# A change to a kernel

A Trainium2 kernel in raw Bass. Each change is traced through the code before it is run; then its result is given, and at the end why.

## The inputs

From the reference program:

~~~python
D_MODEL = 1024
BATCH = 1
SEQ = 256
DEPTH = 4
CTX_LEN = 256
GRID_W = 64
N_MIXERS = 3
WIDTH = D_MODEL
POOL_WINDOWS = (2, 4, 8, 16)
N_POOL_GROUPS = 4
POOL_GROUP = WIDTH // N_POOL_GROUPS
HEAD_DIM = 64
N_HEADS = WIDTH // HEAD_DIM
WIN_ROWS_MAX = 8
WIN_COLS = 16
CONV_WIDTH = 3
EPS = 1e-6
N_POOL_LAYERS = (DEPTH + 2) // 3
N_NA_LAYERS = (DEPTH + 1) // 3
N_CONV_LAYERS = DEPTH // 3
DEPTH_2 = 2
CHUNK = 64
D_HEAD = 64
QBLOCK = 128
ROPE_THETA = 10000.0
A_HEADS = 4
A_DV = 2 * D_HEAD
B_HEADS = 8
B_LOOKBACK = 8
B_BAND = (B_LOOKBACK + 1) * CHUNK
B_MAX_REL = 256
B_REL_SIZE = CHUNK + B_MAX_REL
C_HEADS = 4
C_DV = 2 * D_HEAD
N_BRANCH = 3
D_FF = 2816
A_QK = A_HEADS * 2 * D_HEAD
A_V = A_HEADS * A_DV
B_QKV = B_HEADS * D_HEAD
C_QK = C_HEADS * D_HEAD
C_V = C_HEADS * C_DV
SPLITS = (A_QK, A_QK, A_V, B_QKV, B_QKV, B_QKV, C_QK, C_QK, C_V, C_V, N_BRANCH * D_MODEL)
IN_COLS = sum(SPLITS)
_drawn_inputs = setup_inputs
def setup_inputs(seed=0):
    out = dict(first_inputs(seed))
    for name, value in second_inputs(seed + 1).items():
        if name != "x":
            out[name + "_2"] = value
    return out
def setup_inputs(seed=0):
    import zlib
    import numpy as np
    out = dict(_drawn_inputs(seed))
    spreads = {}
    factors = {'norm_g': 2.746,
     'na_rpb': 8.0,
     'conv_db': 8.0,
     'ffn1_norm_2': 3.905,
     'a_q_norm_2': 7.157,
     'a_k_norm_2': 6.998,
     'a_lambda_k1_2': 3.426,
     'a_subln_2': 13.165,
     'b_q_norm_2': 8.0,
     'b_k_norm_2': 8.0,
     'c_out_norm_2': 6.845,
     'ffn2_norm_2': 3.981,
     'b_rel_bias_2': 3.465}
    for name, (base, spread) in spreads.items():
        noise = np.random.default_rng([zlib.crc32(name.encode()), seed]).standard_normal(out[name].shape)
        drawn = base * np.exp(spread * noise) if base else spread * noise
        out[name] = __import__('jax').numpy.asarray(drawn.astype(out[name].dtype))
    for name, factor in factors.items():
        out[name] = (out[name] * factor).astype(out[name].dtype)
    return out
~~~

## The kernel

This version passes the check below. Parts that the changes do not touch are left out, as marked.

~~~python
from contextlib import ExitStack
import concourse.bass as bass
from concourse import mybir
F32 = mybir.dt.float32
F32R = mybir.dt.float32r
ALU = mybir.AluOpType
ACT = mybir.ActivationFunctionType
AX = mybir.AxisListType
P = 128
D = 1024
SEQ = 256
NT = SEQ // P
# ... lines 13 to 15 left out
HD = 64
# ... lines 17 to 21 left out
FF = 2816
FF_PAIRS, FF_REST = 5, 256
IN_COLS = 7680
# ... lines 25 to 45 left out
NA_COLS, NA_CTX, CTX_RES = 4096, 8192, 12288
# ... lines 47 to 49 left out
POOL_REACH = max(POOL_WINDOWS) // 2
ZT, ZT_ROW, CONV_Y = 8192, SEQ + 2, 8192 + 8 * (SEQ + 2)
NA_ROW = 7680
NA_ORDER = (0, 4, 5, 2, 3, 1, 6, 7)
# ... lines 54 to 59 stand in the diff
CV_ORDER = (2, 4, 3, 5, 0, 6, 1, 7)
CV_Z_BANK, CV_P_BANK = (4, 6, 4, 6), (6, 7, 6, 7)
CV_TAP_BANK = 5
MIX_ORDER = (1, 0, 4, 3, 2, 5, 6, 7, 8, 9, 10, 11, 12, 13, 14)
# ... lines 64 to 72 left out
PLAN = [("p0_in", 16, 4), ("p0_grp", 2, 0), ("p0_out", 8, 2), ("na_in", 32, 8), ("na_out", 8, 2),
# ... lines 74 to 87 left out
class Signal:
    def __init__(self, sem, name, marks):
        self.sem, self.name, self.n, self.marks = sem, name, 0, marks
    def one(self, what):
        self.n += 1
        self.marks[self.name, what] = self.n
        return 1
    def count(self, what):
        return self.marks.get((self.name, what), 1)
def on(base, step, i):
    return base if i is None else i * step + base
def free(ap, dims, at=0):
    return bass.AP(ap.tensor, ap.offset + at, [list(ap.ap[0])] + [list(d) for d in dims])
# ... lines 101 to 106 stand in the diff
            return ctx.enter_context(nc.sbuf_tensor(name, shape, dt))
        def sem(name):
            return ctx.enter_context(nc.semaphore(name))
# ... lines 110 to 115 left out
        proj = sb("proj", [P, NT * IN_COLS])
        bias = sb("bias", [P, 3072])
        pt = sb("pt", [P, 2048])
# ... lines 119 to 126 left out
        rope = sb("rope", [P, 2, NT, HD])
        head_gain = sb("head_gain", [P, 2, HD])
# ... lines 129 to 138 left out
        proj_r = nc.alloc_sbuf_tensor_at("proj_r", [P, NT * IN_COLS], F32R, offset=nc.lookup_mloc(proj).addr)
        ps = ctx.enter_context(nc.psum_tensor("ps", [P, 8, 512], F32))
        raw_in = [sem(f"raw_in{s}") for s in range(SLOTS)]
        ada_in = [[sem(f"ada_in{u}{k}") for k in range(4)] for u in range(2)]
        ada_used, ada_turned, ada_read = sem("ada_used"), sem("ada_turned"), sem("ada_read")
        ada_part, ada_totalled = sem("ada_part"), sem("ada_totalled")
        hi_done = sem("hi_done")
        lo_done = sem("lo_done")
        group_used = sem("group_used")
        acc_free = [sem("acc_free0"), sem("acc_free1")]
        param_in, x_in, ctx_in, const_in = sem("param_in"), sem("x_in"), sem("ctx_in"), sem("const_in")
        bias_in = [sem("bias_in0"), sem("bias_in1")]
        scratch_in, rel_in = sem("scratch_in"), sem("rel_in")
        gate_kept, gate_in = sem("gate_kept"), [sem("gate_in0"), sem("gate_in1")]
        bias_masked = sem("bias_masked")
# ... lines 154 to 159 stand in the diff
        def reads(b, i=None):
            return on(b // 2 + 2, 1, i)
        def ada_place(a):
# ... lines 163 to 165 left out
        def ada_slot(k, a):
            if ada_place(a):
                return proj[:, 8192 + k * 1024:8192 + (k + 1) * 1024]
            return (pt[:, 0:1024], pt[:, 1024:2048], bias[:, 2048:3072], free(proj[:, 0:1], [[1, 1024]], 14336))[k]
        def ada_sum(a, c, dims, at=0):
            return free(full[:, 0:1], dims, (c if conditions(a) > 1 else a % 2) * 512 + at)
# ... lines 172 to 178 left out
        def qk_lo(chunk, rows, at, n):
            o, _ = qk_lo_at(chunk)
            return proj_r[rows, o + at:o + at + n]
# ... lines 182 to 188 left out
        def keys_low(hp):
            return free(proj_r[:, 0:1], [[2 * SEQ, 2], [1, SEQ]], qk_lo_at(key_chunk(hp))[0])
        def keys_bank(hp):
# ... lines 192 to 198 stand in the diff
        def mix_rows_of(i, dims, c=0, at=0):
            return free(full[:, 0:1], dims, (i % 2) * 768 + c * 384 + at)
        def turn_bank(key, t, u):
# ... lines 202 to 221 left out
        def pool_rows(where, streams, c0, n, t0, width, step=1):
            base, at = {"h": (proj[:, 0:1], 0), "two": (qt[:, 0:1, 0:1], 16 * SEQ), "four": (full[:, 0:1], 1024)}[where]
# ... lines 224 to 229 left out
        def pool_gate(f, streams, n=512):
            return free(proj[:, 0:1], [[1, n]], POOL_GATE + f * SEQ * streams)
# ... lines 232 to 249 left out
        def head_rope(m, half=None):
            at, n = ((0, HD) if half is None else (NT * HD + half * 32, 32))
            return free(qt[:, 0:1, 0:1], [[HD, NT], [0, 8], [1, n]], 20 * SEQ + m * 256 + at)
        def plain_rope(half=None):
            at, n = ((0, HD) if half is None else (NT * HD + half * 32, 32))
# ... lines 255 to 266 left out
        def _(sp):
            sent = [0]
            def send(src, dst_shape, i=None):
                g = sent[0]
                slot, prev = g % SLOTS, g - SLOTS
                if prev >= 0:
                    sp.wait_ge(group_used, on(prev + 1, 8, i))
                dst = free(raw[:, slot, 0:1], dst_shape)
                sp.dma_start(dst, src).then_inc(raw_in[slot], 16)
                sent[0] += 1
            def ada_weights(a, some=range(4)):
                v = I["ada_w"][ADA_ORDER[a] // ADA_COLS].rearrange("(c p) n -> p c n", p=P)
                for k in some:
                    before = a - 2 if a <= ADA_PAIRED else a - 1
                    if before >= 0:
                        sp.wait_ge(ada_used, 4 * before + k + 1)
# ... lines 283 to 291 left out
            def narrow(w, blocks, nw, stage=None, prev=None, order=None):
# ... lines 293 to 298 left out
                if stage:
                    for g in range(4 * blocks):
# ... lines 301 to 307 left out
                        if g == 7 and prev:
                            for nb in range(2):
                                x_made(sp, prev, 1, nb)
                            if prev == "p0_out":
                                sp.wait_ge(scratch_in, 16)
# ... lines 313 to 337 left out
            def send_table(dst, src):
                sp.dma_start(dst, src).then_inc(table_in, 16)
            def tables_of(l, part):
                if part == 0:
                    for k, name in enumerate(("a_q_norm_2", "a_k_norm_2")):
                        send_table(head_gain[:, k, :], bass.AP(I[name].tensor, l * HD, [[0, P], [1, HD]]))
                    for k, name in enumerate(("b_q_norm_2", "b_k_norm_2")):
                        for p in (0, HD):
                            send_table(mix_cols[p:p + HD, k:k + 1], bass.AP(I[name].tensor, l * HD, [[1, HD], [1, 1]]))
                if part == 1:
                    for h in range(4):
                        send_table(mix_cols[:, 2 + h:3 + h], bass.AP(I["c_out_norm_2"].tensor, l * 512 + h * P, [[1, P], [1, 1]]))
                    send_table(mix_cols[:, 6:7], bass.AP(I["a_subln_2"].tensor, l * 128, [[1, P], [1, 1]]))
                    if l == 0:
                        sp.wait_ge(rel_in, 16 * 2 * LAYERS)
                    send_table(free(bias[:, 0:1], [[P, 8], [1, P]], 0), bass.AP(rel_rows.tensor, l * P * REL_PITCH + 256,
                                                                            [[REL_PITCH - 1, P], [REL_HEAD, 8], [1, P]]))
                if part == 2:
                    for k, name in enumerate(("a_lambda_q1_2", "a_lambda_k1_2", "a_lambda_q2_2", "a_lambda_k2_2")):
                        send_table(free(qt[:, 0:1, 0:1], [[1, HD]], 22 * SEQ + k * HD), bass.AP(I[name].tensor, l * HD, [[0, P], [1, HD]]))
                    send_table(free(bias[:, 0:1], [[SEQ, 8], [1, SEQ]], 1024), bass.AP(rel_rows.tensor, l * P * REL_PITCH + 128,
                                                                              [[REL_PITCH - 1, P], [REL_HEAD, 8], [1, SEQ]]))
            def keep_rel(l):
                for o, n in ((0, REL_ROW), (REL_ROW, REL_PITCH - REL_ROW)):
                    sp.dma_start(rel_rows[l, :, o:o + n], bass.AP(I["rel"].tensor, l * REL_ROW, [[0, P], [1, n]])).then_inc(rel_in, 16)
            def keep_gates(l):
                sp.wait_ge(dve_done, dve_s.count(("gate_cols", l)))
                for j in range(4):
                    sp.dma_start(bass.AP(gate_scratch.tensor, 2 * D * l + 32 * j, [[P, 2 * KC], [1, 32]]),
                                 gate_cols[32 * j + 16:32 * j + 32, :]).then_inc(gate_kept, 16)
            def gate_rows(l, slots, free_at):
                sp.wait_ge(gate_kept, gates_kept(l))
                sp.wait_ge(ada_used, free_at)
                for s, (where, o) in enumerate(slots):
                    sp.dma_start(free(where[:, 0:1], [[P, KC], [1, P]], o),
                                 bass.AP(gate_scratch.tensor, 2 * D * l + P * s, [[0, P], [2 * P, KC], [1, P]])).then_inc(gate_in[s], 16)
            def pool_weights(j, stage, prev=None):
# ... lines 375 to 380 left out
                gate_rows(3 * j, ((pt, 0), (pt, D))[:2 - j], 4 * max(ADA_AT[stage].values()) + 2)
            ada_weights(0)
            ada_weights(1, (0, 1))
            sp.wait_ge(param_in, 16 * PARAMS)
# ... lines 385 to 387 left out
            for j in range(8):
                if j < 6:
                    sp.wait_ge(dve_done, dve_s.count(("na_l", 2 * j + 1)))
                    load_bias(j + 2)
# ... lines 392 to 397 stand in the diff
            wide(I["conv_w_out"][0], 8)
            gate_rows(2, ((pt, 0),), 4 * max(ADA_AT["cv_in"].values()) + 1)
            pool_weights(1, "p3_in", "cv_out")
# ... lines 401 to 423 left out
            for t, nb in ((0, 0), (0, 1), (1, 0)):
                half = slice(nb * 512, (nb + 1) * 512)
                x_made(sp, last_sum, t, nb)
                sp.dma_start(tile_rows[:, t, half], x_res[:, t, half]).then_inc(out_done, 16)
            quarter = slice(512, 768)
            sp.wait_ge(dve_done, dve_s.count(("last_quarter", 0)))
            sp.dma_start(tile_rows[:, 1, quarter], x_res[:, 1, quarter]).then_inc(out_done, 16)
            sp.wait_ge(out_done, 80)
        @block.gpsimd
        def _(pool):
# ... lines 434 to 438 left out
            def masked(hp):
                pool.wait_ge(bias_in[hp % 2], 128 * (hp // 2 + 1))
                both = free(bias[:, 0:1], [[SEQ, 4], [1, SEQ]], (hp % 2) * 1024)
# ... lines 442 to 459 left out
        def _(act):
            parts = [0]
            def split(n, i=None):
                for _ in range(n):
# ... lines 464 to 468 left out
                    act.activation(w_hi[:, g % SLOTS, :], raw[:, g % SLOTS, :],
                                   ACT.Copy).then_inc(hi_done, 1)
# ... lines 471 to 506 left out
            def rows_normed(key, t):
                act.wait_ge(dve_done, dve_s.count(("rinv", key, t)))
                act.activation(pj(t * D, D, D, t=0), stream(t), ACT.Copy, scale=rstat[:, t:t + 1]).then_inc(act_done, act_s.one(("xn", key, t)))
# ... lines 510 to 512 left out
            def gained(key, t, u, l):
                n = KC // units_of(t)
                act.wait_ge(pe_done, pe_s.count(("tp", key, t, u)))
                for f in range(u * n, (u + 1) * n):
                    v = ps[:, turn_bank(key, t, u), (f % n) * P:(f % n + 1) * P]
                    last = act.activation(v, v, ACT.Identity, scale=gains[:, l, t // 2, f:f + 1],
                                          bias=mods[:, 24 * l + f, t // 2:t // 2 + 1])
                last.then_inc(act_done, act_s.one(("full", key, t, u)))
            def high_of_tile(key, t, prev=None, half=None, some=None, by_act=()):
                n = KC // units_of(t)
                for u in some or (range(units_of(t)) if half is None else units_of_half(t, half)):
# ... lines 524 to 528 left out
                    act.activation(xt_hi[t // 2][:, u * n:(u + 1) * n, (t % 2) * P:(t % 2 + 1) * P],
                                   ps[:, turn_bank(key, t, u), 0:n * P].rearrange("p (c n) -> p c n", c=n),
                                   ACT.Copy).then_inc(act_done, act_s.one(("xhi", key, t, u)))
# ... lines 532 to 571 left out
            def pool_layer(name, j, streams):
                g, b = G0[name + "_in"], B0[name + "_in"]
                def pooled_high(k):
                    if k < 2:
                        act.wait_ge(dve_done, dve_s.count(("pooled", name, k)))
                        act.wait_ge(group_used, g + 12 + k + 1)
                        act.activation(pooled_out(k, streams), pooled_rows(k, streams),
                                       ACT.Copy).then_inc(act_done, act_s.one(("xhi", name + "d", 0, k)))
                        return
                    for s in range(streams):
                        act.wait_ge(pe_done, pe_s.count(("tp", name + "d", s, k)))
                        act.wait_ge(group_used, g + 12 + k + 1)
                        act.activation(xt_hi[s][:, 2 * k:2 * k + 2, :], ps[:, pooled_bank(streams, k, s), :].rearrange("p (c n) -> p c n", c=2),
                                       ACT.Copy).then_inc(act_done, act_s.one(("xhi", name + "d", s, k)))
# ... lines 586 to 640 left out
            def na_high(k):
                act.wait_ge(pe_done, pe_s.count(("tp", "naq", 0, k)))
                act.activation(qk_hi[:, 2 * k:2 * k + 2, :], ps[:, NA_TURN_BANK[k], :].rearrange("p (c n) -> p c n", c=2),
                               ACT.Copy, scale=0.125).then_inc(act_done, act_s.one(("qk_hi", "na", k)))
            def na_keys_high(n):
                act.wait_ge(group_used, G0["na_in"] + 4 * n + 4)
                for hp in range(4 * n - 12, 4 * n - 8):
                    act.activation(keys_high(hp), ps[:, keys_bank(hp), :].rearrange("p (s n) -> p s n", s=2),
                                   ACT.Copy).then_inc(act_done, act_s.one(("keys", hp)))
            def na_z_high(k):
                act.wait_ge(dve_done, dve_s.count(("na_z", k)))
                act.wait_ge(group_used, end_of("na_in") + 1)
                act.activation(xt_hi[0][:, 2 * k:2 * k + 2, :], ps[:, NA_Z_BANK[k], :].rearrange("p (c n) -> p c n", c=2),
                               ACT.Copy).then_inc(act_done, act_s.one(("xhi", "naz", 0, k)))
# ... lines 655 to 659 left out
            def na_layer():
# ... lines 661 to 663 left out
                na_keys_high(3)
                split(2)
                na_keys_high(4)
# ... lines 667 to 676 stand in the diff
                    if 1 <= i <= NA_UNITS:
                        u = i - 1
                        act.wait_ge(dve_done, dve_s.count(("na_m", u)))
                        for c in range(2):
                            e = na_rows_of(u, [[1, 512]], c * 512)
# ... lines 682 to 698 stand in the diff
                            split(1)
                    if 1 <= i <= len(NA_LATE):
                        na_high(NA_LATE[i - 1])
# ... lines 702 to 704 left out
                for t in range(NT):
                    for h in range(4):
                        v = pj(4 * D - SEQ + h * HD, HD, NA_COLS, t=t)
                        r = NA_INV + 24 + 4 * t + h
                        last = act.activation(v, v, ACT.Copy, scale=rstat[:, r:r + 1])
# ... lines 710 to 713 left out
            def conv_layer():
                g, b = G0["cv_in"], B0["cv_in"]
                def high_of_p(k):
                    act.wait_ge(dve_done, dve_s.count(("full", "cvp", 0, k)))
                    act.activation(xt_hi[1][:, 2 * k:2 * k + 2, :], ps[:, CV_P_BANK[k], :].rearrange("p (c n) -> p c n", c=2),
                                   ACT.Copy).then_inc(act_done, act_s.one(("xhi", "cvp", 0, k)))
# ... lines 720 to 733 left out
            def ffn(name, l):
# ... lines 735 to 737 left out
                def pair(n, i=None, ahead=0):
                    split(4 - ahead, i)
                    act.wait_ge(group_used, on(g + 8 * n + 3 + 1, 8, i))
                    rows = pj(0, FF, FF)[:, :, bass.ds(on(n * 512, 512, i), 512)]
                    if late:
                        for t in range(NT):
                            last = act.activation(rows[:, t], ps[:, 2 * (b % 2) + t, :], ACT.Silu, scale=rstat[:, t:t + 1])
                    else:
                        last = act.activation(rows, ps[:, 2 * (b % 2):2 * (b % 2) + 2, :], ACT.Silu)
# ... lines 747 to 749 left out
                def high_of_hidden(j):
# ... lines 751 to 755 left out
                    act.activation(xt_hi[hidden_buffer(j)][:, 2 * (j % 4):2 * (j % 4) + 2, :], ps[:, 4 + j % 4, :].rearrange(
                        "p (c n) -> p c n", c=2), ACT.Copy).then_inc(act_done, act_s.one(("xhi", key, 0, j)))
# ... lines 758 to 779 left out
            def mix(l):
# ... lines 781 to 790 left out
                def root(n):
                    act.wait_ge(dve_done, dve_s.count(("hss", l, n)))
                    c = MIX_STAT[n]
                    act.activation(rstat[:, c:c + 16], stat[:, c:c + 16], ACT.Sqrt, bias=eps[:],
                                   scale=1.0 / HD).then_inc(act_done, act_s.one(("hrms", l, n)))
                def turned(k):
                    act.wait_ge(pe_done, pe_s.count(("tp", f"q{l}", 0, k)))
                    chunk = MIX_TURNS[k][1]
                    act.activation(qt[:, chunk:chunk + 2, :], ps[:, 4 + k % 2, :].rearrange("p (c n) -> p c n", c=2),
                                   ACT.Copy, scale=0.125 if k >= 2 else 1.0).then_inc(act_done, act_s.one(("qt", l, k)))
# ... lines 801 to 811 left out
                def probabilities(i):
# ... lines 813 to 815 left out
                    act.activation(pt[:, (i % 2) * 768:(i % 2) * 768 + 384], ps[:, 6, 0:384],
                                   ACT.Copy).then_inc(act_done, act_s.one(("apt0", l, i)))
# ... lines 818 to 831 left out
                def b_high(i):
                    act.wait_ge(pe_done, pe_s.count(("ao", l, i)))
                    act.activation(qk_hi[:, MIX_Y[1][2] + i - 4, :], ps[:, 7, 0:SEQ],
                                   ACT.Copy).then_inc(act_done, act_s.one(("xhi", f"y1{l}", 0, i - 4)))
# ... lines 836 to 881 left out
                for k in range(4):
                    act.wait_ge(pe_done, pe_s.count(("tp", f"m{l}", 0, k)))
                    act.wait_ge(group_used, end_of(stage) + 1)
                    act.activation(xt_hi[0][:, 2 * k:2 * k + 2, :], ps[:, MERGED_BANK[k], :].rearrange("p (c n) -> p c n", c=2),
                                   ACT.Copy).then_inc(act_done, act_s.one(("xhi", f"m{l}", 0, k)))
# ... lines 887 to 965 left out
        def _(pe):
            held, turned = {}, set()
            def read_out(bank):
                if bank in held:
                    reader, what = held.pop(bank)
                    pe.wait_ge(reader.sem, reader.count(what))
# ... lines 972 to 1197 left out
            def pool_layer(name, l, streams):
# ... lines 1199 to 1226 left out
                for f in range(8):
# ... lines 1228 to 1234 left out
                    if streams > 1:
                        if f == 0:
                            pe.wait_ge(ada_read, max(ADA_AT["p0_in"].values()) + 1)
# ... lines 1238 to 1277 left out
            def na_scores(u):
# ... lines 1279 to 1281 left out
                for part, kc in ((0, key_chunk(hp)), (1, key_chunk(hp) + 4)):
                    for term in range(3):
                        for c in range(2):
                            rows = slice(c * HD, (c + 1) * HD)
                            q = qk_lo(hp, rows, at, P) if term == 1 else qk_hi[rows, hp, at:at + P]
                            keys = qk_lo(kc, rows, 0, SEQ) if term == 2 else qk_hi[rows, kc, :]
# ... lines 1288 to 1290 left out
            def na_turned(u):
                for c in range(2):
                    pe.wait_ge(act_done, act_s.count(("na_e", u, c)))
                    read_out(6 + c)
                    for k in range(4):
                        last = pe.transpose(ps[:, 6 + c, k * P:(k + 1) * P], na_rows_of(u, [[1, P]], c * 512 + k * P), ident[:])
# ... lines 1297 to 1304 stand in the diff
                    for c in range(2):
                        h = 2 * (u // 2) + c
                        if k < 2:
                            v = pj(2 * D + h * HD, HD, NA_COLS, t=k)
# ... lines 1309 to 1315 stand in the diff
                g, b = G0["na_in"], B0["na_in"]
                first_block("na_in", 512, "na", turns={(1, 1): 2, (1, 2): 3})
                for j in range(1, 3):
                    one_block(b + j, g + 4 * j, 512, (0, 1, 2, 3), ada=ada_of("na_in", j),
                              after=max(ada_of("na_in", j - 1).values(), default=None), ctx_key="na" if j == 1 else None)
# ... lines 1321 to 1330 left out
                for k in range(4):
# ... lines 1332 to 1334 left out
                    if k == 0:
                        pe.wait_ge(ada_read, max(ADA_AT["na_in"].values()) + 1)
                        na_turn(0)
                        na_turn(1)
                def out_group(k):
# ... lines 1340 to 1344 left out
                    go, bo = G0["na_out"], B0["na_out"]
# ... lines 1346 to 1353 left out
                def turn_gate(k):
                    reader = dve_s if k < 3 else act_s
                    pe.wait_ge(reader.sem, reader.count(("na_g", k)))
# ... lines 1357 to 1365 left out
                for i in range(NA_UNITS + 2):
                    if i < NA_UNITS:
# ... lines 1368 to 1371 left out
                        na_scores(i)
                        if i != 8:
                            gate_part(i)
# ... lines 1375 to 1384 stand in the diff
                        gate_part(i)
                    if 1 <= i <= len(NA_LATE):
                        if i == 1:
# ... lines 1388 to 1390 left out
                na_values(NA_UNITS - 1)
# ... lines 1392 to 1395 left out
                last_chunks("na_out", "naz", 4, 8, (0, 1), lambda k: k, "cv")
            def conv_layer():
                g, b = G0["cv_in"], B0["cv_in"]
                def block(n):
                    one_block(b + n, g + 4 * n, 512, (0, 1), ada=ada_of("cv_in", n),
                              after=max(ada_of("cv_in", n - 1).values(), default=None), between=between.get(n))
# ... lines 1402 to 1464 left out
            def mix(l):
# ... lines 1466 to 1477 left out
                def turn_heads(k):
                    if k in (6, 7):
                        pe.wait_ge(acc_free[(b + 3) % 2], reads(b + 3))
                    else:
                        pe.wait_ge(dve_done, dve_s.count(("rows", l, min(k // 2, 2))))
                    turn(f"q{l}", 0, k, lambda t, c: pj(MIX_TURNS[k][0] + c * P, P, IN_COLS, t=t),
                         ((act_s if k < 4 else dve_s), ("qt", l, k)), bank=4 + k % 2)
                def scores(i):
                    if i in (0, 4):
                        pe.wait_ge(dve_done, dve_s.count(("keys", l, BK if i else AK)))
                    for k in {0: (2, 3), 4: (6, 7), 8: (8, 9)}.get(i, ()):
                        reader = act_s if k < 4 else dve_s
                        pe.wait_ge(reader.sem, reader.count(("qt", l, k)))
# ... lines 1491 to 1498 left out
                    for o, still, moving in parts:
                        for c in range(2):
                            rows = slice(c * HD, (c + 1) * HD)
# ... lines 1502 to 1513 left out
                def values(i):
                    if i in (0, 4, 8):
                        n = {0: 4, 4: 5, 8: 7}[i]
                        pe.wait_ge(acc_free[(b + n) % 2], reads(b + n))
                    if i < MIX_SOFT:
                        pe.wait_ge(act_done, act_s.count(("apt0", l, i)))
                        if i >= 4:
                            pe.wait_ge(dve_done, dve_s.count(("apt1", l, i)))
                    else:
                        pe.wait_ge(dve_done, dve_s.count(("al", l, i)))
                    read_out(7)
                    if 4 <= i < MIX_SOFT:
                        for t in range(NT):
                            for kt in range(t + 1):
                                for c in range(2):
                                    e = (i % 2) * 768 + c * 384 + (t + kt) * P
                                    last = pe.matmul(ps[c * HD:(c + 1) * HD, 7, t * P:(t + 1) * P],
                                                     pj(BV + (2 * (i - 4) + c) * HD, HD, IN_COLS, t=kt), pt[:, e:e + P],
                                                     start=kt == 0, stop=kt == t)
                        last.then_inc(pe_done, pe_s.one(("ao", l, i)))
                        held[7] = (dve_s, ("xt", f"y1{l}", 0, i - 4))
                        return
                    for c in range(1 if i < 4 else 2):
                        col = AV + i * P if i < 4 else CV + (2 * (i - 8) + c) * P
                        for t in range(NT):
                            for kt in range(t + 1):
                                e = (i % 2) * 768 + c * 384 + (t + kt) * P
                                w = pt[:, e:e + P] if i < MIX_SOFT else full[:, e:e + P]
                                o = (c * 2 + t) * P
                                last = pe.matmul(ps[:, 7, o:o + P], w, pj(col, P, IN_COLS, t=kt), start=kt == 0, stop=kt == t)
                    last.then_inc(pe_done, pe_s.one(("ao", l, i)))
                    held[7] = (dve_s, ("aout", l, i))
# ... lines 1546 to 1610 left out
            pe.transpose(ps[:, 4, 112:240], proj[:, P:2 * P], ident[:]).then_inc(pe_done, pe_s.one("cols"))
# ... lines 1612 to 1622 left out
        def _(dve):
# ... lines 1624 to 1774 left out
            def gated_sum(stage, key, t, nb):
# ... lines 1776 to 1779 left out
                rows, o = (bias, 2048) if key == "na" else (pt, (t // 2) * D)
                dve.tensor_tensor(v, v, rows[:, o + nb * 512:o + (nb + 1) * 512], ALU.mult).then_inc(dve_done, dve_s.one(("gated", stage, t, nb)))
# ... lines 1782 to 1831 left out
            def pool_layer(name, l, j, streams):
                g, b = G0[name + "_in"], B0[name + "_in"]
                def pooling():
# ... lines 1835 to 1838 left out
                    def rows(c, t, width):
# ... lines 1840 to 1887 left out
                for n in range(3):
# ... lines 1889 to 1893 left out
                    for s in range(streams):
                        to = free(proj[:, 0:1], [[1, 1024]], (0 if n else POOL_TOKENS) + s * 1024)
# ... lines 1896 to 1919 left out
            def na_layer():
# ... lines 1921 to 1936 left out
                    last.then_inc(acc_free[(b + n) % 2], 1)
                def values(u):
                    dve.wait_ge(pe_done, pe_s.count(("na_out", u)))
# ... lines 1940 to 1949 stand in the diff
                    if u == NA_UNITS - 1:
                        dve.wait_ge(dve_done, dve_s.count(("na_r", u)))
                        r = rstat[:, NA_INV + 24:NA_INV + 32]
# ... lines 1953 to 1958 left out
                def gate_scaled(k):
# ... lines 1960 to 1962 left out
                    for t in range(NT):
                        o = 3 * D + k * SEQ + t * NA_COLS
                        gate = free(proj[:, 0:1], [[HD, 4], [1, HD]], o)
                        last = dve.scalar_tensor_tensor(out=gate, in0=gate, scalar=0.5,
                                                        in1=free(rstat[:, 0:1], [[1, 4], [0, HD]], NA_INV + 8 * k + 4 * t),
                                                        op0=ALU.mult, op1=ALU.mult)
# ... lines 1969 to 1975 stand in the diff
                    dve.wait_ge(act_done, act_s.count(("xhi", "naz", 0, k)))
                    dve.tensor_tensor(xt_lo[0][:, 2 * k:2 * k + 2, :], ps[:, NA_Z_BANK[k], :].rearrange("p (c n) -> p c n", c=2),
                                      xt_hi[0][:, 2 * k:2 * k + 2, :].bitcast(F32), ALU.subtract)\
                       .then_inc(dve_done, dve_s.one(("xt", "naz", 0, k)))
                for i in range(NA_UNITS + 2):
# ... lines 1981 to 1987 stand in the diff
                                          free(bias[:, 0:1], [[512, 2], [1, SEQ]], ((i // 2) % 2) * 1024 + (i % 2) * SEQ),
                                          ALU.add).then_inc(dve_done, dve_s.one(("na_l", i)))
                        dve.wait_ge(dve_done, dve_s.count(("na_l", i)))
                        dve.reduce_max(stat[:, (i % 4) * 2:(i % 4) * 2 + 2], na_rows_of(i, [[512, 2], [1, 512]]),
# ... lines 1992 to 1994 left out
                    if i == NA_UNITS:
                        gated(0)
                    if i >= 2:
# ... lines 1998 to 2005 stand in the diff
                        z_low(0)
                        gated(1)
                        z_low(1)
# ... lines 2009 to 2011 left out
                values(NA_UNITS - 1)
# ... lines 2013 to 2016 left out
            def conv_layer():
# ... lines 2018 to 2027 left out
                def z_turned(h, some):
                    dve.wait_ge(acc_free[(b + 2 * h + 1) % 2], reads(b + 2 * h + 1))
                    last = squares_turned(
                        lambda q, n: free(proj[32 * q:32 * q + 32, 0:1], [[ZT_ROW, 4], [P, NT], [1, 32]], ZT + 4 * h * ZT_ROW + 1 + n),
                        lambda i, n: free(proj[32 * i:32 * i + 32, 0:1], [[P, 4], [NA_COLS, NT], [1, 32]], D + h * 512 + n), some)
                    if 3 in some:
                        last.then_inc(dve_done, dve_s.one(("zt", h)))
                def taps(k):
# ... lines 2036 to 2038 left out
                    for tap in (1, 0, 2):
                        for f in (2 * k, 2 * k + 1):
                            acc = ps[:, CV_TAP_BANK, (f % 2) * SEQ:(f % 2 + 1) * SEQ]
                            z = free(proj[:, 0:1], [[1, SEQ]], ZT + f * ZT_ROW + tap)
# ... lines 2043 to 2045 left out
                            else:
                                y = free(proj[:, 0:1], [[1, SEQ]], CONV_Y + f * SEQ) if tap == 2 else acc
# ... lines 2048 to 2055 left out
                def times_conv(k):
                    dve.wait_ge(pe_done, pe_s.count(("tp", "cvp", 0, k)))
                    v = ps[:, CV_P_BANK[k], :]
                    dve.tensor_tensor(v, v, free(proj[:, 0:1], [[1, 512]], CONV_Y + k * 512), ALU.mult)                       .then_inc(dve_done, dve_s.one(("full", "cvp", 0, k)))
# ... lines 2060 to 2064 left out
                dve.memset(free(proj[:, 0:1], [[ZT_ROW, 8], [1, 1]], ZT + SEQ + 1), 0.0).then_inc(dve_done, dve_s.one("cv_pad"))
# ... lines 2066 to 2093 left out
            def ffn(name, l):
# ... lines 2095 to 2105 left out
                def turned(k):
# ... lines 2107 to 2111 left out
                    for i in range(4):
                        for q in range(4):
                            rows = free(proj[32 * i:32 * i + 32, 0:1], [[P, n], [FF, NT], [1, 32]], 4 * k * P + 32 * q)
# ... lines 2115 to 2117 left out
                for i in range(FF_PAIRS):
                    dve.wait_ge(group_used, g + 8 * i + 7 + 1)
                    dve.wait_ge(acc_free[b % 2], reads(b + 2 * i))
                    gated(pj(i * 512, 512, FF), 2 * ((b + 1) % 2), slice(0, 512)).then_inc(acc_free[(b + 1) % 2], 1)
                    if i < 2:
                        turned(i)
                for j in range(11):
                    if j == 2:
# ... lines 2126 to 2128 left out
                        gated(h, 2 * (b % 2), slice(FF_REST, 2 * FF_REST)).then_inc(acc_free[b % 2], 1)
# ... lines 2130 to 2138 left out
            def mix_tables(l, j):
# ... lines 2140 to 2144 left out
                if j == 2:
                    dve.wait_ge(dve_done, dve_s.count(("lam_p", l, 2)))
                    dve.tensor_reduce(lam[:, 0:2], free(qt[:, 0:1, 0:1], [[2 * HD, 2], [1, HD]], 22 * SEQ), AX.X, ALU.add).then_inc(dve_done, dve_s.one(("lam_in", l)))
# ... lines 2148 to 2162 left out
            def mix(l):
# ... lines 2164 to 2203 left out
                dve.tensor_tensor(k, k, head_rstd(0), ALU.mult).then_inc(dve_done, dve_s.one(("rows", l, 0)))
# ... lines 2205 to 2209 left out
                dve.wait_ge(dve_done, dve_s.count(("rows", l, 0)))
# ... lines 2211 to 2293 left out
                def probabilities(i):
# ... lines 2295 to 2297 left out
                    dve.tensor_copy(pt[:, (i % 2) * 768 + 384:(i % 2) * 768 + 768], ps[:, 7, 0:384]).then_inc(dve_done, dve_s.one(("apt1", l, i)))
# ... lines 2299 to 2522 left out
~~~

## The check

Each version is built for the chip and then run in the instruction-level simulator with its race detector on. The run must end, and the outputs must be finite and agree with the reference within bounds. A version can fail by a data race, a semaphore race, a deadlock, NaN or inf, wrong values, a read of memory that it has not written, or a refusal by the build. The simulator fills memory that was never written with NaN and refuses most reads of bytes that still belong to an earlier tile.

## Change 1, to the kernel above

~~~diff
--- before.py
+++ after.py
@@ -54,6 +54,7 @@
 NA_EARLY, NA_LATE = (0, 1), (2, 3)
 NA_TURN_BANK = (6, 7, 3, 3)
 NA_UNITS = 16
+NA_SQUARED = (0, 2, 4, 6, 8, 10)
 NA_Z_BANK = (3, 5, 6, 7)
 NA_INV = 16
 REL_PITCH = 3072
@@ -101,6 +102,7 @@
 def program(nc, I, out, marks):
     na_rows = nc.dram_tensor("na_rows", (GRID_W, NA_ROW), F32, kind="Internal").ap()
     rel_rows = nc.dram_tensor("rel_rows", (LAYERS, P, REL_PITCH), F32, kind="Internal").ap()
+    na_squares = nc.dram_tensor("na_squares", (P, 1024), F32, kind="Internal").ap()
     gate_scratch = nc.dram_tensor("gate_scratch", (DEPTH, KC, 2, P), F32, kind="Internal").ap()
     with ExitStack() as ctx:
         def sb(name, shape, dt=F32):
@@ -154,6 +156,7 @@
         table_in = sem("table_in")
         final_gain_in = sem("final_gain_in")
         decay_in = sem("decay_in")
+        na_kept, na_placed = sem("na_kept"), sem("na_placed")
         out_done = sem("out_done")
         pe_done, act_done, dve_done = sem("pe_done"), sem("act_done"), sem("dve_done")
         pe_s, act_s, dve_s, part_s = (Signal(x, n, marks) for x, n in ((pe_done, "pe"), (act_done, "act"), (dve_done, "dve"), (ada_part, "part")))
@@ -192,7 +195,13 @@
             b = B0["na_in"] + 3 + hp // 4
             return 2 * (b % 2) + hp % 2 + 4 * (hp % 4 // 2)
         def na_out_bank(u):
-            return 2 if u < NA_UNITS - 3 else 4
+            return 3 if u == NA_SQUARED[-1] else 2 if u < NA_UNITS - 3 else 4
+        def na_due(i):
+            return [u for u in range(NA_UNITS - 1) if u + (5 if u in NA_SQUARED else 3) == i]
+        def na_last_of(k):
+            return 4 * k + 2 if 4 * k + 2 in NA_SQUARED else 4 * k + 3
+        def na_placed_rows(dims, at=0, rows=slice(0, P)):
+            return free(proj[rows, 0:1], dims, CTX_RES + D + at)
         def na_rows_of(u, dims, at=0):
             where, o = ((full, 0), (full, 1024), (proj, CTX_RES))[u % 3]
             return free(where[:, 0:1], dims, o + at)
@@ -392,6 +401,7 @@
                 send(I["na_w_out"][0][j * P:(j + 1) * P, :], [[1, D]])
                 if j in (1, 3):
                     keep_rel(j // 2)
+            sp.wait_ge(na_kept, 16 * len(NA_SQUARED))
             gate_rows(1, ((bias, 2048),), 4 * max(ADA_AT["na_in"].values()) + 3)
             keep_gates(2)
             narrow(I["conv_w_in"][0], 8, 512, "cv_in", "na_out", CV_ORDER)
@@ -667,10 +677,24 @@
                 split(4)
                 na_high(0)
                 na_high(1)
+                def keep_squares(u):
+                    act.wait_ge(dve_done, dve_s.count(("na_sq", u)))
+                    if u:
+                        act.wait_ge(na_placed, 64 * (u // 2))
+                    act.dma_start(na_squares[:], bias[:, 2048:3072]).then_inc(na_kept, 16)
+                def place_squares(u):
+                    act.wait_ge(na_kept, 16 * (u // 2 + 1))
+                    if u:
+                        act.wait_ge(pe_done, pe_s.count(("na_out", u - 2)))
+                    for kq in range(4):
+                        act.dma_start(na_placed_rows([[256, 4], [1, 256]], 0, slice(32 * kq, 32 * kq + 32)),
+                                      bass.AP(na_squares.tensor, 256 * kq, [[1024, 32], [32 * 1024, 4], [1, 256]])).then_inc(na_placed, 16)
                 for i in range(NA_UNITS + 2):
                     if i < NA_UNITS:
                         act.wait_ge(pe_done, pe_s.count(("na_s", i)))
-                        if i >= 3:
+                        if i - 3 in NA_SQUARED:
+                            act.wait_ge(dve_done, dve_s.count(("na_sq", i - 3)))
+                        elif i >= 3:
                             act.wait_ge(pe_done, pe_s.count(("na_t", i - 3, 1)))
                         act.activation(na_rows_of(i, [[512, 2], [1, 256]], 256), ps[:, 4:6, 256:512],
                                        ACT.Copy).then_inc(act_done, act_s.one(("na_c", i)))
@@ -682,17 +706,22 @@
                             m, r = (u % 4) * 2 + c, 8 + (u % 4) * 2 + c
                             act.activation(e, e, ACT.Exp, bias=stat[:, m:m + 1],
                                            accum_out=stat[:, r:r + 1]).then_inc(act_done, act_s.one(("na_e", u, c)))
+                    if i - 3 in NA_SQUARED:
+                        keep_squares(i - 3)
+                    if i - 4 in NA_SQUARED:
+                        place_squares(i - 4)
                     if i in (7, 15):
                         na_gate(6 + i // 8)
                     if i == NA_UNITS:
                         na_z_high(0)
                     if i >= 2:
                         u = i - 2
-                        act.wait_ge(pe_done, pe_s.count(("na_t", u, 1)))
-                        if u >= 2:
-                            act.wait_ge(pe_done, pe_s.count(("na_out", u - 2)))
-                        act.activation(pt[:, (u % 2) * 1024 + 512:(u % 2) * 1024 + 1024], ps[:, 7, :],
-                                       ACT.Copy).then_inc(act_done, act_s.one(("na_pt", u, 1)))
+                        if u not in NA_SQUARED:
+                            act.wait_ge(pe_done, pe_s.count(("na_t", u, 1)))
+                            if u >= 2:
+                                act.wait_ge(pe_done, pe_s.count(("na_out", u - 2)))
+                            act.activation(pt[:, (u % 2) * 1024 + 512:(u % 2) * 1024 + 1024], ps[:, 7, :],
+                                           ACT.Copy).then_inc(act_done, act_s.one(("na_pt", u, 1)))
                         if i == NA_UNITS:
                             na_z_high(1)
                         if i % 2 == 0:
@@ -1297,8 +1326,11 @@
                     last.then_inc(pe_done, pe_s.one(("na_t", u, c)))
                     held[6 + c] = ((act_s if c else dve_s), ("na_pt", u, c))
             def na_values(u):
-                pe.wait_ge(dve_done, dve_s.count(("na_pt", u, 0)))
-                pe.wait_ge(act_done, act_s.count(("na_pt", u, 1)))
+                if u in NA_SQUARED:
+                    pe.wait_ge(na_placed, 64 * (u // 2 + 1))
+                else:
+                    pe.wait_ge(dve_done, dve_s.count(("na_pt", u, 0)))
+                    pe.wait_ge(act_done, act_s.count(("na_pt", u, 1)))
                 bank = na_out_bank(u)
                 read_out(bank)
                 for k in range(4):
@@ -1309,7 +1341,8 @@
                         else:
                             v = pj(D + h * HD, HD, 2048, t=k - 2, at=NA_CTX)
                         o = (u % 2) * 1024 + c * 512 + k * P
-                        last = pe.matmul(ps[c * HD:(c + 1) * HD, bank, 0:P], v, pt[:, o:o + P], start=k == 0, stop=k == 3)
+                        maps = na_placed_rows([[256, 4], [1, 32]], 32 * (4 * c + k)) if u in NA_SQUARED else pt[:, o:o + P]
+                        last = pe.matmul(ps[c * HD:(c + 1) * HD, bank, 0:P], v, maps, start=k == 0, stop=k == 3)
                 last.then_inc(pe_done, pe_s.one(("na_out", u)))
                 held[bank] = (dve_s, ("na_o", u))
             def na_layer():
@@ -1375,10 +1408,13 @@
                     if i == NA_UNITS:
                         turn_gate(0)
                         turn_gate(1)
-                    if i >= 2:
+                    due = na_due(i)
+                    for u in due[:-1]:
+                        na_values(u)
+                    if i >= 2 and i - 2 not in NA_SQUARED:
                         na_turned(i - 2)
-                    if i >= 3:
-                        na_values(i - 3)
+                    for u in due[-1:]:
+                        na_values(u)
                     if i == NA_UNITS + 1:
                         out_group(0)
                     if i == 8:
@@ -1940,10 +1976,17 @@
                     dve.tensor_copy(pj((u // 4) * SEQ + (u % 2) * P, P, NA_COLS, t=(u // 2) % 2),
                                     ps[:, na_out_bank(u), 0:P]).then_inc(dve_done, dve_s.one(("na_o", u)))
                 def turned(u):
-                    dve.wait_ge(pe_done, pe_s.count(("na_t", u, 0)))
-                    if u >= 2:
-                        dve.wait_ge(pe_done, pe_s.count(("na_out", u - 2)))
-                    dve.tensor_copy(pt[:, (u % 2) * 1024:(u % 2) * 1024 + 512], ps[:, 6, :]).then_inc(dve_done, dve_s.one(("na_pt", u, 0)))
+                    if u in NA_SQUARED:
+                        dve.wait_ge(act_done, act_s.count(("na_e", u, 1)))
+                        if u:
+                            dve.wait_ge(na_kept, 16 * (u // 2))
+                        dve.transpose(free(bias[:, 0:1], [[32, 8], [256, 4], [1, 32]], 2048),
+                                      na_rows_of(u, [[P, 8], [32, 4], [1, 32]])).then_inc(dve_done, dve_s.one(("na_sq", u)))
+                    else:
+                        dve.wait_ge(pe_done, pe_s.count(("na_t", u, 0)))
+                        if u >= 2:
+                            dve.wait_ge(pe_done, pe_s.count(("na_out", u - 2)))
+                        dve.tensor_copy(pt[:, (u % 2) * 1024:(u % 2) * 1024 + 512], ps[:, 6, :]).then_inc(dve_done, dve_s.one(("na_pt", u, 0)))
                     dve.wait_ge(act_done, act_s.count(("na_e", u, 1)))
                     at = NA_INV + u // 4 * 8 + u % 2 * 4 + u // 2 % 2 * 2
                     dve.reciprocal(rstat[:, at:at + 2], stat[:, 8 + (u % 4) * 2:10 + (u % 4) * 2]).then_inc(dve_done, dve_s.one(("na_r", u)))
@@ -1969,7 +2012,7 @@
                     last.then_inc(dve_done, dve_s.one(("na_g", k)))
                 def gated(k):
                     dve.wait_ge(pe_done, pe_s.count(("tp", "nag", 0, k)))
-                    dve.wait_ge(dve_done, dve_s.count(("na_o", 4 * k + 3)))
+                    dve.wait_ge(dve_done, dve_s.count(("na_o", na_last_of(k))))
                     z = ps[:, NA_Z_BANK[k], :].rearrange("p (c n) -> p c n", c=2)
                     dve.tensor_tensor(z, z, pj(k * SEQ, SEQ, NA_COLS), ALU.mult).then_inc(dve_done, dve_s.one(("na_z", k)))
                 def z_low(k):
@@ -1981,7 +2024,7 @@
                     if i < NA_UNITS:
                         dve.wait_ge(bias_masked, i // 2 + 1)
                         dve.wait_ge(pe_done, pe_s.count(("na_s", i)))
-                        if i >= 3:
+                        if i >= 3 and i - 3 not in NA_SQUARED:
                             dve.wait_ge(pe_done, pe_s.count(("na_t", i - 3, 1)))
                         dve.wait_ge(act_done, act_s.count(("na_c", i)))
                         dve.tensor_tensor(na_rows_of(i, [[512, 2], [1, SEQ]]), ps[:, 4:6, 0:SEQ],
@@ -1998,8 +2041,8 @@
                         turned(i - 2)
                     if i == NA_UNITS:
                         gate_made(7)
-                    if i >= 3:
-                        values(i - 3)
+                    for u in na_due(i):
+                        values(u)
                     if i == NA_UNITS // 2 - 1:
                         gate_made(6)
                     if i == NA_UNITS:
~~~

### Trace

1. Hunks in order.
   - `NA_SQUARED` names units 0, 2, 4, 6, 8, 10.
   - `na_squares` is new DRAM, 128 x 1024 F32. `na_kept` and `na_placed` are new semaphores.
   - `na_out_bank(10)` becomes 3. `na_due` and `na_last_of` set order. `na_placed_rows` is proj from 12288+1024 = 13312 to 14336.
   - SP waits `na_kept` 96 before `gate_rows(1)` writes bias 2048.
   - ACT gains `keep_squares` (i=u+3) and `place_squares` (i=u+4). It skips `na_pt(u,1)` for squared units, and `na_c` waits `na_sq`.
   - PE skips `na_turned` for squared units, and `na_values` reads the placed rows at i=u+5.
   - DVE `turned` transposes squared units into bias 2048:3072. `gated` waits `na_last_of(k)`, and `na_l` drops the `na_t` wait for squared units.

2. Layout. Is the transposed map right? The input AP `[[P, 8], [32, 4], [1, 32]]` walks m=4c+k, then kq. The VectorE transpose works on independent 32x32 blocks, as the Trainium skill's VectorE page says. So bias[32pq+j, 256kq+32m+i] = e[query 32pq+i, column 128m+32kq+j]. `keep_squares` copies this row for row into DRAM. `place_squares` at kq reads offset 256kq with steps 1024 (j), 32768 (pq) and 1 (256), and writes partitions 32kq+j at 256pq. The result is proj[32kq+j, 256pq+32m+i]. `na_placed_rows([[256, 4], [1, 32]], 32*(4c+k))` then gives key 32kq+j on the partition and queries 32pq+i in order. This is the same operand as `pt[:, o:o+P]` held.

3. Shapes and legality. Transpose input and output are both 8x4x32. Each placing DMA has 32x4x256 on both sides, and its SBUF side takes partitions only from dim 0. The largest placed element is 768+224+31 = 1023, inside 1024. The moving operand has two free dims (4, 32) against an output of 128 columns. The counts agree, though the Trainium skill does not say whether the builder wants equal ranks. Everything is F32, as v and pt were. ACT may issue DMAs (HWDGE).

4. Semaphore values, first trips.
   - Unit 0: DVE i=2 waits `na_e(0,1)` and transposes. ACT i=3 waits `na_sq(0)`, and the keep takes `na_kept` to 16. ACT i=4 waits 16, and four DMAs take `na_placed` to 64. PE i=5 waits 64.
   - Unit 2: DVE i=4 waits `na_kept` 16 before overwriting bias. ACT i=5 waits `na_placed` 64 before overwriting DRAM. ACT i=6 waits `na_kept` 32 and `na_out(0)` before placing.
   - Unit 10: DVE waits 80. ACT i=13 waits 320, and ACT i=14 waits 96 and `na_out(8)`. PE i=15 waits 384.

5. Can DMAs sharing a semaphore fill a count early? Four placings are in flight at once, but every wait asks for their full sum. The next set comes after `act.wait_ge(pe_done, pe_s.count(("na_out", u - 2)))`, which itself follows PE's full wait. The next keep comes after place's `na_kept` wait. Each total is therefore unique.

6. Does the row buffer get overwritten under the transpose? At i=3 ACT writes buffer 0 after `wait_ge(dve_done, na_sq(0))`. The DVE write `na_l(3)` has lost its PE wait but still waits `na_c(3)`, which itself followed `na_sq(0)`. That covers the DVE write too. For i=4, unit 1 keeps `na_t(1,1)` on both engines.

7. Due list by hand: 1→4, 0→5, 3→6, 2→7, 5→8, 4→9, 7→10, 6→11, 9→12, 8→13, 11→14, 10 and 12→15, 13→16, 14→17, and 15 after the loop. None is missing or doubled. The last of chunk 0 is unit 2 (7 after 6), of chunk 1 unit 6, of chunk 2 unit 10, and of chunk 3 unit 15. `na_last_of` returns 2, 6, 10, 15.

8. Deadlock at the changeover? ACT i=14 `na_pt(12,1)` waits `na_out(10)`, and so does DVE `turned(12)`. PE issues `na_values(10)` at i=15, ahead of `na_turned(13)` through `due[:-1]`. Before it stand `na_scores(15)` and `gate_part(15)`. The score banks were read by `na_c(14)` and `na_l(14)`, both at the top of iteration 14. `place_squares(10)` stands before the blocked `na_pt` in ACT's stream. `na_turned(13)` then waits for `na_pt(12)`, now released. Had unit 10 followed `na_turned(13)`, this would have been a cycle; the slicing avoids it. DVE i=15 runs `turned(13)`, then `values(10)` and `values(12)`, while PE has both outputs in separate banks.

9. Bank 3. Earlier users in the unit loop are `NA_TURN_BANK` entries 2 and 3, turned around i=1 and 2. `read_out(bank)` collects the held reader. Later, `turn_gate(0)` targets bank 3 (`NA_Z_BANK[0]`) at i=16, and held[3] is then `na_o(10)`, a copy made by DVE at i=15, so the wait can be met. Could the gate block accumulate in bank 3? Bank 2 carried outputs up to unit 12 through both gate blocks, and blocks come as bank pairs, so pair 0/1 is implied. The `gate_part` lines are left out.

10. pt halves. Odd units use the upper half and wait `na_out(u-2)`, also odd. Unit 12 is the first writer of the lower half, and 14 waits for 12. For banks 6 and 7, the first `na_turned` is now unit 1 and `read_out` pops whatever `na_turn` left there.

11. bias 2048:3072 is also `ada_slot(2)`. Is it idle? PE waits `ada_read` for the last na_in piece before the unit loop, so those reads precede `na_s(0)`, and `na_e(0,1)` reaches DVE after that. Later pieces belong to cv_in and p3_in, sent by SP after `sp.wait_ge(na_kept, 96)`. The masks stay below 2048. `gate_rows(1)` writes only after all six keeps have read.

12. Does that SP wait starve anyone? `load_bias(7)`, for units 14 and 15, and the eight na_out sends precede it. keep(10) at ACT i=13 depends on none of SP's later transfers. The ACT loop's one split on each even i≥2 gives eight.

13. proj 13312:14336. Units with u%3==2 already overwrite 12288:13312. Context K/V end at 12288 and ada slot 3 starts at 14336. The placed range is the second tile of the context residual, dead once the context rows are normed. `qk_lo_at` is left out, so a low part there cannot be excluded from print. After unit 10 nothing reads the placed rows, and conv ends at 12304.

14. stat reuse: exp(u+4) waits `na_m(u+4)`, which DVE issues after `reciprocal(u)`, so removing the `na_t` path loses nothing. The mark order of `na_r` is unchanged.

15. Weighing. No printed line yields a fault. The layout, counts and issue order at i=14 and 15 agree. The riskiest new access is the placing DMA into proj 13312. Its reuse is closed by the `na_out(u - 2)` wait and its read by `na_placed` 64*(u//2+1). What remains is the unseen `qk_lo_at` and the rank of the moving operand. The forecast is a pass.

Verdict before the run: it passes the check (chance of passing: 80 in 100).

### Result

The version passed the check. It also gave the right result on a Trainium2 chip.

## Why change 1 passed

A near version failed with a data race:

~~~text
RaceCondition: Single-core race (core 0)
WRITE(bias) without proper synchronization with prior op READ(bias) that updates na_kept to 96, but this WRITE only waited on na_kept >= 80. Both are SDMA packets (numbered per (queue, engine) ring, over the whole run, in the order their producers registered them): prior is packets on HWDGE queue of Activation (qActDynamicHW) engines 0,1,2,3,4,5,6,7,8,9,10,11,12,13,14,15 (#42 on engine 0); current is packets on HWDGE queue of SP (qSPDynamicHW) engines 0,1,2,3,4,5,6,7,8,9,10,11,12,13,14,15 (#217 on engine 0): different DMA queues, and nothing but a waited semaphore orders packets across queues. [cut]
[cut]
~~~

From that version to this one:

~~~diff
--- before.py
+++ after.py
@@ -402,4 +402,5 @@
                 if j in (1, 3):
                     keep_rel(j // 2)
+            sp.wait_ge(na_kept, 16 * len(NA_SQUARED))
             gate_rows(1, ((bias, 2048),), 4 * max(ADA_AT["na_in"].values()) + 3)
             keep_gates(2)
~~~

The easiest place to break is bias 2048:3072. The change makes it the staging buffer: DVE transposes each squared unit into it, and ACT's `act.dma_start(na_squares[:], bias[:, 2048:3072])` reads it six times. SP then refills the same columns with `gate_rows(1, ((bias, 2048),), ...)`, on another DMA queue. `sp.wait_ge(na_kept, 16 * len(NA_SQUARED))` waits for 96, the full count of all six reads.

The near version lacked only that line. Its message names a WRITE(bias) on SP's queue against the READ(bias) that brings `na_kept` to 96, with only 80 waited for. The writer is likely `gate_rows(1)`, which the restored line directly precedes. The 80 equals DVE's wait before unit 10, `16 * (u // 2)`; by which semaphore SP inherits it is not shown. `gate_rows` itself waits only for `gate_kept` and `ada_used`, and neither covers unit 10's read.

The deciding rule is in the message, "nothing but a waited semaphore orders packets across queues", and the Trainium skill's DMA page agrees for two DMAs on different queues: only a waited full completion count orders them. The kernel before the change had no ACT DMA reading bias, so it needed no such wait. Whether the near version's race would corrupt a chip run was not run.

The trace in hindsight. The forecast was right. Step 11 decided it, with step 4's counts: `gate_rows(1)` writes only after all six keeps, at 96, and step 12 shows that the wait starves nothing. The result settles the doubts about the moving operand's rank (step 3), bank 3 during the gate blocks (step 9) and `qk_lo_at` (step 13) for this program. Steps 9 and 13 rested on left-out lines: that blocks use bank pairs, and that the context residual is dead by then. Step 11 never weighed what SP would know without the new wait, which is what the near version's run supplies.

To carry over. When a change makes one queue's DMA read a buffer that another queue's DMA later refills, check that the refilling queue waits for the full count of the last read, since a wait inherited through other engines may stop one transfer short.
